# A change to a kernel

A Trainium2 kernel in Tile. Each change is traced through the code before it is run; then its result is given, and at the end why.

## The inputs

From the reference program:

~~~python
D_MODEL = 1024
BATCH = 1
SEQ = 1024
DEPTH = 1
DEC_BATCH = 8
DEC_SEQ = 16
PAST_LEN = 256
CHUNK = 64
SGU_CHUNK = 128
SGU_WIDTH = D_MODEL // 2
SGU_GROUPS = 4
SGU_GROUP_DIM = SGU_WIDTH // SGU_GROUPS
SB_HEADS = 8
SB_HEAD_DIM = 64
SB_WIDTH = SB_HEADS * SB_HEAD_DIM
MIX_WIDTH = SGU_WIDTH + SB_WIDTH
IN_WIDTH = 2 * SGU_WIDTH + 3 * SB_WIDTH
SB_Q_BLOCK = 128
N_MEM = 256
MEM_HEADS = 4
MEM_HEAD_DIM = D_MODEL // MEM_HEADS
D_FF = -(-8 * D_MODEL // (3 * 256)) * 256
EPS = 1e-6
kernel_name = 'hybrid_sgu_stickbreak_stream_step'
_drawn_inputs = setup_inputs
def setup_inputs(seed: int = 0) -> dict:
    key = jax.random.key(seed)
    ks = jax.random.split(key, 32)
    f32 = jnp.float32
    def nrm(k, shape, scale=1.0):
        return jax.random.normal(k, shape, f32) * scale
    def gain(k, shape):
        return 1.0 + 0.05 * jax.random.normal(k, shape, f32)
    L = DEPTH
    return {
        'x_prompt': nrm(ks[0], (BATCH, SEQ, D_MODEL)),
        'x_sample': nrm(ks[1], (DEC_BATCH, DEC_SEQ, D_MODEL)),
        'cache_sb_k': nrm(ks[2], (L, DEC_BATCH, PAST_LEN, SB_HEADS, SB_HEAD_DIM)),
        'cache_sb_v': nrm(ks[3], (L, DEC_BATCH, PAST_LEN, SB_HEADS, SB_HEAD_DIM)),
        'cache_mem_k': nrm(ks[4], (L, DEC_BATCH, N_MEM, MEM_HEADS, MEM_HEAD_DIM)),
        'cache_mem_v': nrm(ks[5], (L, DEC_BATCH, N_MEM, MEM_HEADS, MEM_HEAD_DIM)),
        'mem_prompt': nrm(ks[6], (BATCH, N_MEM, D_MODEL)),
        'ln_mix': gain(ks[7], (L, D_MODEL)),
        'w_in': nrm(ks[8], (L, D_MODEL, IN_WIDTH), D_MODEL ** -0.5),
        'g_sgu_v': gain(ks[9], (L, SGU_GROUPS, SGU_GROUP_DIM)),
        'w_sgu': nrm(ks[10], (L, SGU_GROUPS, SGU_CHUNK, SGU_CHUNK), SGU_CHUNK ** -0.5),
        'b_sgu': 1.0 + 0.01 * jax.random.normal(ks[11], (L, SGU_GROUPS, SGU_CHUNK), f32),
        'g_out_sgu': gain(ks[12], (L, SGU_WIDTH)),
        'g_out_sb': gain(ks[13], (L, SB_WIDTH)),
        'w_out': nrm(ks[14], (L, MIX_WIDTH, D_MODEL), MIX_WIDTH ** -0.5),
        'ln_mem': gain(ks[15], (L, D_MODEL)),
        'w_mq': nrm(ks[16], (L, D_MODEL, D_MODEL), D_MODEL ** -0.5),
        'w_mk': nrm(ks[17], (L, D_MODEL, D_MODEL), D_MODEL ** -0.5),
        'w_mv': nrm(ks[18], (L, D_MODEL, D_MODEL), D_MODEL ** -0.5),
        'w_mo': nrm(ks[19], (L, D_MODEL, D_MODEL), D_MODEL ** -0.5),
        'ln_ffn': gain(ks[20], (L, D_MODEL)),
        'w_ffn_gate': nrm(ks[21], (L, D_MODEL, D_FF), D_MODEL ** -0.5),
        'w_ffn_up': nrm(ks[22], (L, D_MODEL, D_FF), D_MODEL ** -0.5),
        'w_ffn_down': nrm(ks[23], (L, D_FF, D_MODEL), D_FF ** -0.5),
        'ln_final': gain(ks[24], (D_MODEL,)),
    }
def setup_inputs(seed=0):
    import zlib
    import numpy as np
    out = dict(_drawn_inputs(seed))
    spreads = {}
    factors = {'b_sgu': 8.0, 'ln_mem': 8.0}
    for name, (base, spread) in spreads.items():
        noise = np.random.default_rng([zlib.crc32(name.encode()), seed]).standard_normal(out[name].shape)
        drawn = base * np.exp(spread * noise) if base else spread * noise
        out[name] = __import__('jax').numpy.asarray(drawn.astype(out[name].dtype))
    for name, factor in factors.items():
        out[name] = (out[name] * factor).astype(out[name].dtype)
    return out
~~~

## The kernel

This version passes the check below. Parts that the changes do not touch are left out, as marked.

~~~python
import math
from contextlib import ExitStack
from itertools import chain, cycle, zip_longest
import concourse.bass as bass
import concourse.tile as tile
from concourse import bass_utils, mybir
from concourse._compat import with_exitstack
F32 = mybir.dt.float32
F32R = mybir.dt.float32r
AF = mybir.ActivationFunctionType
ALU = mybir.AluOpType
PSUM = bass.MemoryType.PSUM
DRAM = bass.MemoryType.DRAM
P = 128
D = 1024
KC = D // P
NT = 9
TOK = NT * P
NP = 1024
GRP = 384
NG = TOK // GRP
# ... lines 22 to 27 stand in the diff
NC_CONST = 128 + 128 + 128 + 16 + 2 + 8
@with_exitstack
def stream_step(ctx: ExitStack, tc: tile.TileContext, I, O, cst):
    nc = tc.nc
# ... lines 32 to 38 stand in the diff
    cur = {}
    def nm(s):
        uid[0] += 1
        return f"{s}_{uid[0]}"
    def banks(**tags):
        cur.clear()
# ... lines 45 to 51 stand in the diff
    ident = csb[:, 0:128]
    trilT = csb[:, 128:256]
    causal = csb[:, 256:384]
    causal_s = csb[:, 384:400]
    ones = csb[:, 400:402]
    own = csb[:, 402:410]
    mhalf = const.tile([P, 4], F32, name="mhalf")
    nc.gpsimd.memset(mhalf, -0.5)
    zero1 = const.tile([P, 1], F32, name="zero1")
    nc.gpsimd.memset(zero1, 0.0)
    gsb = const.tile([P, 4], F32, name="gsb")
    q_d = dram.tile([4, 2, P, TOK], F32, name="q_d")
    k_d = dram.tile([4, 2, P, TOK], F32, name="k_d")
    v_d = dram.tile([NP, 8, P], F32, name="v_d")
    oT_d = dram.tile([512, TOK], F32, name="oT_d")
    a_d = dram.tile([TOK, 512], F32, name="a_d")
    xa_d = dram.tile([TOK, D], F32, name="xa_d")
# ... lines 69 to 74 stand in the diff
    x_p = I["x_prompt"].rearrange("o t d -> (o t) d")
    x_s = I["x_sample"].rearrange("b q d -> (b q) d")
    y_p = O[0].rearrange("o t d -> (o t) d")
    y_s = O[1].rearrange("b q d -> (b q) d")
    k_p = O[2].rearrange("l b t h d -> (l b t) (h d)")
    v_p = O[3].rearrange("l b t h d -> (l b t) (h d)")
    mk_o = O[4].rearrange("l b t h d -> (l b t) (h d)")
    mv_o = O[5].rearrange("l b t h d -> (l b t) (h d)")
    k_s = O[6].rearrange("l b q h d -> (l b q) (h d)")
    v_s = O[7].rearrange("l b q h d -> (l b q) (h d)")
    sgv_s = O[8].rearrange("l b q g e -> (l b q) (g e)")
    csk = I["cache_sb_k"].rearrange("l b t h d -> (l b) t (h d)")
    csv = I["cache_sb_v"].rearrange("l b t h d -> (l b) t (h d)")
    cmk = I["cache_mem_k"].rearrange("l b t h d -> (l b) t (h d)")
    cmv = I["cache_mem_v"].rearrange("l b t h d -> (l b) t (h d)")
    w_in = I["w_in"].rearrange("l k n -> (l k) n")
    w_out = I["w_out"].rearrange("l k n -> (l k) n")
    w_mq = I["w_mq"].rearrange("l k n -> (l k) n")
    w_mk = I["w_mk"].rearrange("l k n -> (l k) n")
    w_mv = I["w_mv"].rearrange("l k n -> (l k) n")
    w_mo = I["w_mo"].rearrange("l k n -> (l k) n")
    w_g = I["w_ffn_gate"].rearrange("l k n -> (l k) n")
    w_u = I["w_ffn_up"].rearrange("l k n -> (l k) n")
    w_d = I["w_ffn_down"].rearrange("l k n -> (l k) n")
    def split(hi, lo, src, gain=None):
        if gain is not None:
            nc.scalar.activation(hi, src, AF.Copy, scale=gain)
            nc.vector.scalar_tensor_tensor(out=lo, in0=src, scalar=gain, in1=hi.bitcast(F32), op0=ALU.mult, op1=ALU.subtract)
            return
        nc.scalar.copy(hi, src)
        nc.vector.tensor_tensor(out=lo, in0=src, in1=hi.bitcast(F32), op=ALU.subtract)
    def mm3(out, lh, ll, rh, rl, first, last):
        nc.tensor.matmul(out, lhsT=lh, rhs=rh, start=first, stop=False)
        nc.tensor.matmul(out, lhsT=lh, rhs=rl, start=False, stop=False)
        nc.tensor.matmul(out, lhsT=ll, rhs=rh, start=False, stop=last)
    def bcast(pl, src, n, name):
        t = pl.tile([P, n], F32, name=name, bufs=1)
        nc.sync.dma_start(t, src.partition_broadcast(P))
        return t
    def inv_rms(ss, n=1):
        r = sm(n)
        nc.gpsimd.tensor_scalar(out=ss, in0=ss, scalar1=EPS, scalar2=None, op0=ALU.add)
        nc.gpsimd.tensor_tensor(out=r, in0=ss, in1=mhalf[:, :n], op=ALU.pow)
        return r
    def norm(npool, xt, gb, bufs=1):
        xs = npool.tile([P, D], F32, tag="xs", bufs=bufs, name=nm("xs"))
        ss = sm()
        nc.scalar.activation(xs, xt, AF.Square, scale=1.0 / 32, accum_out=ss)
        r = inv_rms(ss)
        nc.vector.scalar_tensor_tensor(out=xs, in0=xt, scalar=r, in1=gb, op0=ALU.mult, op1=ALU.mult)
        return xs
    def turn(xs, hT, i):
        g, c = divmod(i, 3)
        for half in range(2):
            tr = ps("tr", [P, 4, P])
            for j in range(4):
                kc = half * 4 + j
                nc.tensor.transpose(tr[:, j, :], xs[:, kc * P:(kc + 1) * P], ident)
            ks = slice(half * 4, half * 4 + 4)
            split(hT[g][0][:, ks, c * P:(c + 1) * P], hT[g][1][:, ks, c * P:(c + 1) * P], tr)
    def norm_T(npool, xt, gb, hT, i):
        turn(norm(npool, xt, gb), hT, i)
    def alloc_hT(pl, name):
        return [(pl.tile([P, KC, GRP], F32R, name=f"{name}h{g}"), pl.tile([P, KC, GRP], F32R, name=f"{name}l{g}"))
                for g in range(NG)]
    rawp = pool(ctx, "raw", bufs=3)
    wr = pool(ctx, "wr", bufs=4)
    def wtile(pl, src, shape):
        raw = rawp.tile(shape, F32, tag="raw", name=nm("raw"))
        nc.sync.dma_start(raw, src)
        h = pl.tile(shape, F32R, tag="w", name=nm("wh"))
        l = pl.tile(shape, F32R, tag="w", name=nm("wl"))
        split(h, l, raw)
        return h, l
    def wcols(pl, w, c0):
        return wtile(pl, w[:, c0:c0 + P].rearrange("(k p) n -> p k n", p=P), [P, KC, P])
    stB = ctx.enter_context(ExitStack())
    bhp = pool(stB, "b_h", bufs=2, side="right")
    vhls, qls, got = [], [], {}
    def head_in(h):
        e, c2 = h % 2, h // 2
        if e == 0:
            ql = bhp.tile([P, NP], F32R, tag="ql", name=nm("ql"))
            nc.sync.dma_start(ql.bitcast(F32), q_d[c2, 1, :, 0:NP])
            qls.append(ql)
        es = slice(e * 64, e * 64 + 64)
        qhh = bhp.tile([P, NP], F32R, tag="qhh", name=nm("qhh"))
        khl = bhp.tile([P, NP], F32R, tag="khl", name=nm("khl"))
        for n in range(2):
            half = slice(n * 64, n * 64 + 64)
            nc.sync.dma_start(khl[half].bitcast(F32), k_d[c2, n ^ e, es, 0:NP])
            nc.sync.dma_start(qhh[half].bitcast(F32), q_d[c2, 0, es, 0:NP])
        if e == 0:
            vhl = bhp.tile([P, 8, 2, P], F32R, tag="vhl", name=nm("vhl"))
            nc.sync.dma_start(vhl.bitcast(F32), v_d[:, h:h + 2, :].rearrange("(n p) e d -> p n e d", p=P))
            vhls.append(vhl)
        got[h] = qhh, qls[-1], khl, vhls[-1]
    with ExitStack() as st:
        banks(acc=(1, 2), tr=(3, 4), z=(5, 6))
        hp = pool(st, "a_h")
        hT = alloc_hT(hp, "ha")
        w2 = pool(st, "a_w", bufs=6)
        sp = pool(st, "a_sgu")
        bt = sp.tile([P, 2, 4], F32, name="bt")
        wsT = sp.tile([P, 2, 4, P], F32, name="wsT")
        stA = ExitStack()
        npool = pool(stA, "a_n", bufs=2)
        ap = pool(stA, "a_s", bufs=2)
        wcount = [0]
        def wgroup(w, c0):
            got = []
            for k in range(4):
                pl = wr if wcount[0] % 5 < 2 else w2
                wcount[0] += 1
                got.append(wtile(pl, w[k * 256:(k + 1) * 256, c0:c0 + 512].rearrange("(j p) n -> p j n", p=P), [P, 2, 512]))
            return got
        def tok_mm(i, wg):
            g, c = divmod(i, 3)
            acc = ps("acc", [P, 512])
            for kc in range(KC):
                wh, wl = wg[kc // 2]
                mm3(acc, hT[g][0][:, kc, c * P:(c + 1) * P], hT[g][1][:, kc, c * P:(c + 1) * P],
                    wh[:, kc % 2, :], wl[:, kc % 2, :], kc == 0, kc == KC - 1)
            return acc
        def x_in(i):
            xt = npool.tile([P, D], F32, tag="xt", name=nm("xt"))
            nc.sync.dma_start(xt, rows(x_p, x_s, i))
            return xt
        cold = npool.tile([P, D], F32, tag="xs", bufs=2, name="cold")
        nc.vector.memset(cold[:, 0:512], 0.0)
        for n in range(4):
            nc.tensor.matmul(ps("acc", [P, 512]), lhsT=cold[:, 0:P], rhs=cold[:, 0:512], start=True, stop=True)
        xt = x_in(0)
        gmix = bcast(npool, I["ln_mix"].rearrange("l d -> (l d)"), D, "gmix")
        nc.sync.dma_start(csb, cst)
        xs = norm(npool, xt, gmix, 2)
        turn(xs, hT, 0)
        wg = wgroup(w_in, 1536)
        xs = norm(npool, x_in(1), gmix, 2)
        turn(xs, hT, 1)
        for i in range(NT):
            if i + 2 < NT:
                xs = norm(npool, x_in(i + 2), gmix, 2)
            acc = tok_mm(i, wg)
            if i + 2 < NT:
                turn(xs, hT, i + 2)
            ko = ap.tile([P, 512], F32, tag="ko", name=nm("ko"))
            nc.scalar.copy(ko, acc)
            nc.scalar.dma_start(rows(k_p, k_s, i), ko)
            tr = ps("tr", [P, 4, P])
# ... lines 225 to 230 left out
        wg = wgroup(w_in, 2048)
        for i in range(NT):
            acc = tok_mm(i, wg)
# ... lines 234 to 236 left out
            if i < 8:
                vt = rawp.tile([P, 8, 2, 64], F32R, tag="raw", name=nm("vt"))
                split(vt[:, :, 0], vt[:, :, 1], acc.rearrange("p (h d) -> p h d", h=8))
                nc.gpsimd.dma_start(v_d[i * P:(i + 1) * P], vt.rearrange("p h n d -> p h (n d)").bitcast(F32))
        for c in range(4):
            wh, wl = wcols(w2 if c in (0, 3) else wr, w_in, 1024 + c * P)
            for g in range(NG):
                acc = ps("acc", [P, GRP])
# ... lines 245 to 251 left out
        wg = wgroup(w_in, 512)
        ap = pool(st, "a_g", bufs=2)
        nc.sync.dma_start(gsb, I["g_out_sb"].rearrange("l (c p) -> p (l c)", p=P))
        gv = bcast(sp, I["g_sgu_v"].rearrange("l g e -> (l g e)"), 512, "gv")
# ... lines 256 to 258 left out
        wsr = rawp.tile([P, 2, 4, P], F32, tag="raw", name="wsr")
# ... lines 260 to 267 left out
            tr = ps("tr", [P, 4, P])
# ... lines 269 to 273 left out
        def sgu_v(i):
            acc = tok_mm(i, wg)
# ... lines 276 to 280 left out
            ss = sm(4)
# ... lines 282 to 300 left out
        wg = wgroup(w_in, 0)
        for i in range(NT):
            acc = tok_mm(i, wg)
# ... lines 304 to 311 left out
            ss = sm()
# ... lines 313 to 319 left out
    with ExitStack() as st:
        banks(acc=(1, 2), z=(5, 6, 7), tr=(3, 4), av=(0,), first=(0, 7))
        mp = pool(st, "bm_c", bufs=2)
        kp = pool(st, "bs_k")
        cp = pool(st, "bs_c")
        sp = pool(st, "b_s", bufs=4)
        w2 = pool(st, "bm_w", bufs=4)
# ... lines 327 to 337 left out
        def sticks(w, zmm, right=None):
# ... lines 339 to 358 left out
        def pair(h, c, got):
            sh = {}
            spans = [(512, 2 * c), (0, 2 * c)] if c >= 2 else [(0, 2 * c)]
            for part, (s, _) in enumerate(spans):
                for qb in (2 * c, 2 * c + 1):
                    e = (qb + 1) * P if part == 0 else 512
                    yield chunk(h, c, qb, s, e, part, len(spans) - 1, sh, got)
        def chunk(h, c, qb, s, e, part, last, sh, got):
# ... lines 367 to 385 left out
            tr = ps("tr", [P, 4, P])
# ... lines 387 to 395 left out
            for j in range(n):
                lo = P if part == 0 and j == n - 1 else 0
# ... lines 398 to 411 left out
        def streams_in():
            for t, src in ((qsr, q_d), (ksr, k_d)):
                lo = tp.tile([P, 4, 256], F32R, tag="ath", name=nm("lo"))[:, :, 0:P].bitcast(F32)
# ... lines 415 to 436 left out
                tr = ps("tr", [P, 4, P])
# ... lines 438 to 454 left out
            tr = ps("tr", [P, 2, P])
            for n in range(2):
                tp_(tr[:, n, :], a[:, n * P:(n + 1) * P], ident)
            at = kp.tile([P, 2, P], F32, tag="at", name=nm("at"))
# ... lines 459 to 461 left out
            av = ps("tr", [P, 4, 32])
# ... lines 463 to 474 left out
            tr = ps("tr", [P, P])
# ... lines 476 to 483 left out
                av = ps("tr", [P, B, 2, Q])
# ... lines 485 to 493 left out
        def mem_load(j):
            raw = rawp.tile([P, 2, 512], F32, tag="raw", name=nm("raw"))
            if j < 16:
                w, _, half = sets[j // 4]
# ... lines 498 to 503 left out
        def mem_split(j, raw, pend):
            pl = cwp if j >= 20 else wr if j % 2 else w2
            hl = [pl.tile([P, 2, 512], F32R, tag="w", name=nm("mw")) for _ in range(2)]
# ... lines 507 to 510 left out
        raws, ws, pend, held = {}, {}, [], []
        def memory():
            for half in range(2):
                for n in range(2):
                    tr = ps("first", [P, 4, P])
                    for j in range(4):
                        kc = half * 4 + j
                        tp_(tr[:, j, :], mrs[n][:, kc * P:(kc + 1) * P], ident)
                    ks = slice(half * 4, half * 4 + 4)
                    hi, lo = mTh[:, ks, n * P:(n + 1) * P], mTl[:, ks, n * P:(n + 1) * P]
# ... lines 521 to 533 left out
            for j in range(16):
                if j % 4 == 0:
                    accs = [ps("acc", [P, 512]) for _ in range(2)]
# ... lines 537 to 539 left out
                for n in range(2):
# ... lines 541 to 544 left out
                    for i in range(2):
                        kc = 2 * k + i
# ... lines 547 to 552 left out
                if k == 3:
                    _, dst, half = sets[j // 4]
# ... lines 555 to 559 left out
        def merge_a():
            xs = mp.tile([P, 2, D], F32, tag="mt", name="xs2")
            aT = mp.tile([P, 2, 2, 4, P], F32R, tag="mt", name="aT2")
            def load(i):
                ar = mp.tile([P, 512], F32, tag="mo", name=nm("ar"))
                nc.sync.dma_start(ar, a_d[i * P:(i + 1) * P, :])
                xt = xs[:, i % 2]
                nc.sync.dma_start(xt, rows(x_p, x_s, i))
                return i, ar, xt
            def prep(i, ar, xt):
                tr = ps("tr", [P, 4, P])
                for c in range(4):
                    tp_(tr[:, c, :], ar[:, c * P:(c + 1) * P], ident)
                ah, al = aT[:, i % 2, 0], aT[:, i % 2, 1]
                split(ah, al, tr)
                return xt, ah, al
            ins = [load(0), load(1)]
# ... lines 577 to 584 left out
            for i in range(NT):
                xt, ah, al = cur
# ... lines 587 to 590 left out
                for half in range(2):
                    pa = ps("acc", [P, 512])
# ... lines 593 to 604 left out
                    hs = slice(half * 512, (half + 1) * 512)
# ... lines 606 to 638 left out
            mr = rawp.tile([P, D], F32, tag="raw", name=f"mr{n}")
            nc.sync.dma_start(mr, mem[n * P:(n + 1) * P, :])
            mrs.append(mr)
        raws[0] = mem_load(0)
# ... lines 643 to 658 left out
        for _ in fill:
# ... lines 660 to 662 left out
    with stD:
        stH = ExitStack()
        hp = pool(stH, "d_h", side="right")
        hT = alloc_hT(hp, "hd")
        with ExitStack() as st:
            banks(acc=(5, 6), tr=(3, 7))
            npool = pool(st, "c_n", bufs=3)
            cp = pool(st, "c_s", bufs=2)
            gmem = bcast(npool, I["ln_mem"].rearrange("l d -> (l d)"), D, "gmem")
            def merge_load(i):
                xt = npool.tile([P, D], F32, tag="xt", name=nm("xt"))
                nc.sync.dma_start(xt, xa_d[i * P:(i + 1) * P, :])
                return xt
            def merge_in(i, xt):
                orr = cp.tile([P, 4, P], F32, tag="or", name=nm("or"))
                nc.sync.dma_start(orr, oT_d[:, i * P:(i + 1) * P].rearrange("(c p) t -> p c t", p=P))
                oh = cp.tile([P, 4, P], F32R, tag="oh", name=nm("oh"))
                ol = cp.tile([P, 4, P], F32R, tag="ol", name=nm("ol"))
# ... lines 681 to 685 left out
                sp_ = ps("tr", [P, 2])
                nc.tensor.matmul(sp_, lhsT=sq1, rhs=ones, start=True, stop=True)
                ss = sm()
                nc.vector.tensor_copy(ss, sp_[:, 0:1])
                return i, xt, oh, ol, inv_rms(ss)
            def merge(i, xt, oh, ol, rb):
                for half in range(2):
                    hs = slice(half * 512, (half + 1) * 512)
                    pb = ps("acc", [P, 512])
# ... lines 695 to 700 left out
            wo = [ws[20 + c] for c in range(4)]
            ins = [merge_in(0, loaded[0])]
# ... lines 703 to 712 left out
        banks(acc=(1, 4), z=(2,), tr=(0, 7), pv=(5,), ss=(3,), ov=(6,))
        stL = ctx.enter_context(ExitStack())
        qp = pool(stL, "d_q", bufs=4)
        kp = pool(stL, "d_k")
        ap = pool(stL, "d_a", bufs=2)
        zp = pool(stL, "e_z")
        sk = pool(stL, "e_k", bufs=2)
# ... lines 720 to 725 left out
        def queries(h):
            got = []
            for dc in range(2):
                wh, wl = wcols(wr, w_mq, (2 * h + dc) * P)
                qr = qp.tile([P, TOK], F32, tag="qr", name=nm("qr"))
                for g in range(NG):
                    acc = ps("acc", [P, GRP])
                    for kc in range(KC):
                        mm3(acc, wh[:, kc, :], wl[:, kc, :], hT[g][0][:, kc, :], hT[g][1][:, kc, :], kc == 0, kc == KC - 1)
                    nc.scalar.activation(qr[:, g * GRP:(g + 1) * GRP], acc, AF.Copy, scale=0.0625)
                got.append(qr)
            return got
        def split_blocks(t, j, src):
            v = t[:, j].rearrange("p g (b w) -> p g b w", w=W)
            split(v[:, :, :, 0:Q], v[:, :, :, 64:64 + Q], src.rearrange("p (g b q) -> p g b q", g=2, b=4))
        def flat(t):
            return t.rearrange("p n k -> p (n k)")
        def keys(pl, kr):
            tr = ps("tr", [P, 2, 2, P])
            for dc in range(2):
                for n in range(2):
                    nc.tensor.transpose(tr[:, dc, n, :], kr[:, n, dc * P:(dc + 1) * P], ident)
            kth = pl.tile([P, 2, 2, P], F32R, tag="kth", name=nm("kth"))
            ktl = pl.tile([P, 2, 2, P], F32R, tag="ktl", name=nm("ktl"))
            split(kth, ktl, tr)
            return kth, ktl
        def values(pl, vr):
            vh = pl.tile([P, 2, 256], F32R, tag="vh", name=nm("vh"))
            vl = pl.tile([P, 2, 256], F32R, tag="vl", name=nm("vl"))
            split(vh, vl, vr)
            return vh, vl
        def pairs(src, cs):
            for b in range(0, B, 2):
                r = sk.tile([P, 2, 2, 256], F32, tag="raw", name=nm("raw"))
                nc.sync.dma_start(r, src[b:b + 2, :, cs].rearrange("b (n p) d -> p b n d", p=P))
                yield b, r[:, 0]
                yield b + 1, r[:, 1]
        def softmax(pl, s_, np_):
            r = slice(0, np_)
            nmx, tot, rc = sm(2), sm(2), sm(2)
            nc.vector.tensor_reduce(out=nmx[r], in_=s_[r], axis=mybir.AxisListType.X, op=ALU.max, negate=True)
            p = pl.tile([P, 2, 256], F32, tag="p", name=nm("p"))
            for t in range(2):
                nc.scalar.activation(p[r, t], s_[r, t], AF.Exp, bias=nmx[r, t:t + 1], accum_out=tot[r, t:t + 1])
            nc.vector.reciprocal(out=rc[r], in_=tot[r])
            for t in range(2):
                nc.vector.tensor_scalar(out=p[r, t], in0=p[r, t], scalar1=rc[r, t:t + 1], scalar2=None, op0=ALU.mult)
            return p
        def prompt_head(h, qr):
            cs = slice(h * 256, (h + 1) * 256)
            r = rawp.tile([P, 2, 2, 256], F32, tag="raw", name=nm("raw"))
            nc.sync.dma_start(r[:, 0], mk_o[:, cs].rearrange("(n p) d -> p n d", p=P))
            nc.sync.dma_start(r[:, 1], mv_o[:, cs].rearrange("(n p) d -> p n d", p=P))
            kth, ktl = keys(kp, r[:, 0])
            vh, vl = values(kp, r[:, 1])
            for c in range(4):
                qh = ap.tile([P, 2, 256], F32R, tag="qh", name=nm("qh"))
                ql = ap.tile([P, 2, 256], F32R, tag="ql", name=nm("ql"))
                for dc in range(2):
                    split(qh[:, dc], ql[:, dc], qr[dc][:, c * 256:(c + 1) * 256])
                s_ = ps("z", [P, 2, 256])
                for t in range(2):
                    ts_ = slice(t * P, (t + 1) * P)
                    for dc in range(2):
                        mm3(s_[:, t], qh[:, dc, ts_], ql[:, dc, ts_], flat(kth[:, dc]), flat(ktl[:, dc]), dc == 0, dc == 1)
                p = softmax(ap, s_, P)
                tr = ps("tr", [P, 2, 2, P])
                for n in range(2):
                    for t in range(2):
                        nc.tensor.transpose(tr[:, n, t], p[:, t, n * P:(n + 1) * P], ident)
                pth = ap.tile([P, 2, 256], F32R, tag="pth", name=nm("pth"))
                ptl = ap.tile([P, 2, 256], F32R, tag="ptl", name=nm("ptl"))
                split(pth, ptl, tr.rearrange("p n t k -> p n (t k)"))
                ov = ps("pv", [P, 2, 256])
                for dc in range(2):
                    ds_ = slice(dc * P, (dc + 1) * P)
                    for n in range(2):
                        mm3(ov[:, dc, :], vh[:, n, ds_], vl[:, n, ds_], pth[:, n, :], ptl[:, n, :], n == 0, n == 1)
                oe = ap.tile([P, 2, 256], F32, tag="oe", bufs=1, name=nm("oe"))
                nc.scalar.copy(oe, ov)
                nc.scalar.dma_start(omT_d[c][cs, :].rearrange("(c p) t -> p c t", p=P), oe)
                yield
        lo_, hi_ = slice(0, 64), slice(64, 128)
        def fold(src, tag):
            t = sa.tile([P, 2, 256], F32, tag="t", name=nm("t"))
            nc.scalar.copy(t[lo_], src[hi_])
            d = sa.tile([P, 2, 256], F32, tag=tag, name=nm(tag))
            nc.vector.tensor_tensor(out=d[lo_], in0=src[lo_], in1=t[lo_], op=ALU.add)
            return d
        def stream_head(h, qr):
            cs = slice(h * 256, (h + 1) * 256)
            for dc in range(2):
                split_blocks(qm, dc, qr[dc][:, NP:TOK])
            ss = ps("ss", [P, 2, 256])
            for b, kr in pairs(cmk, cs):
                kt = keys(sk, kr)
                g, b4 = divmod(b, 4)
                for dc in range(2):
                    for n in range(2):
                        nc.tensor.matmul(ss[:, g], lhsT=qm[:, dc, g, b4 * P:(b4 + 1) * P], rhs=flat(kt[n][:, dc]),
                                         start=b4 == 0 and dc == 0 and n == 0, stop=b4 == 3 and dc == 1 and n == 1)
                if b % 4 == 3:
                    yield
            p = softmax(sa, fold(ss, "s"), 64)
            tr = ps("tr", [P, 2, P])
            for n in range(2):
                for g in range(2):
                    nc.tensor.transpose(tr[:, n, g * 64:(g + 1) * 64], p[lo_, g, n * P:(n + 1) * P], ident[lo_, lo_])
            for n in range(2):
                split_blocks(pm, n, tr[:, n])
            ov = ps("ov", [P, 2, 256])
            for b, vr in pairs(cmv, cs):
# ... lines 838 to 843 left out
                if b % 4 == 3:
                    yield
            oe = fold(ov, "s")
            tr = ps("tr", [P, 2, P])
            for dc in range(2):
                for g in range(2):
                    nc.tensor.transpose(tr[:, dc, g * 64:(g + 1) * 64], oe[lo_, g, dc * P:(dc + 1) * P], ident[lo_, lo_])
            ot = sa.tile([P, 2, P], F32, tag="ot", name=nm("ot"))
            nc.vector.tensor_copy(ot, tr)
            nc.sync.dma_start(omT_d[4][cs, :].rearrange("(c p) t -> p c t", p=P), ot)
        qr = queries(0)
        stW, wo = ExitStack(), []
        for h in range(4):
            if h == 3:
                stH.close()
                wp = pool(stW, "f_w", bufs=12, side="right")
            for c, _ in enumerate(zip_longest(prompt_head(h, qr), stream_head(h, qr))):
                if h == 3 and c < 3:
                    wo += [wtile(wp, w_mo[k * P:(k + 1) * P, :], [P, D]) for k in (2 * c, 2 * c + 1)]
            if h < 3:
# ... lines 864 to 943 stand in the diff
                hs = slice(half * 512, (half + 1) * 512)
                if half == 0:
                    nc.vector.scalar_tensor_tensor(out=xr[i][:, hs], in0=xr[i][:, hs], scalar=r, in1=gfin[:, hs], op0=ALU.mult, op1=ALU.mult)
                    nc.sync.dma_start(rows(y_p, y_s, i)[:, hs], xr[i][:, hs])
# ... lines 948 to 976 stand in the diff
        "ln_mem", "w_mq", "w_mk", "w_mv", "w_mo", "ln_ffn", "w_ffn_gate", "w_ffn_up", "w_ffn_down", "ln_final"]
_OUTS = [(1, 1024, 1024), (8, 16, 1024), (1, 1, 1024, 8, 64), (1, 1, 1024, 8, 64), (1, 1, 256, 4, 256),
         (1, 1, 256, 4, 256), (1, 8, 16, 8, 64), (1, 8, 16, 8, 64), (1, 8, 16, 4, 128)]
def _constants():
    import numpy as np
    p = np.arange(P)
    c = np.zeros((P, NC_CONST), np.float32)
    c[:, 0:128] = p[:, None] == p[None, :]
    c[:, 128:256] = p[:, None] <= p[None, :]
    c[:, 256:384] = np.where(p[None, :] >= p[:, None], -1e30, 0.0)
    c[:, 384:400] = np.where(np.arange(Q)[None, :] >= (p % Q)[:, None], -1e30, 0.0)
    c[:, 400:402] = 1.0
    c[:, 402:410] = p[:, None] // Q == np.arange(B)[None, :]
    return c
def kernel(**inputs):
    import numpy as np
    import concourse.bacc as bacc
    from concourse.bass_utils import run_bass_kernel_spmd
    nc = bacc.Bacc("TRN2", target_bir_lowering=False, num_devices=1)
    arrays, args = {}, {}
    for name in _INS:
        a = np.ascontiguousarray(inputs[name])
        arrays[f"in_{name}_dram"] = a
        args[name] = nc.dram_tensor(f"in_{name}_dram", a.shape, mybir.dt.from_np(a.dtype), kind="ExternalInput").ap()
    c = _constants()
    arrays["in_constants_dram"] = c
    cst = nc.dram_tensor("in_constants_dram", c.shape, F32, kind="ExternalInput").ap()
    outs = [nc.dram_tensor(f"out_{i}_dram", s, F32, kind="ExternalOutput").ap() for i, s in enumerate(_OUTS)]
# ... lines 1005 to 1008 left out
~~~

## The check

Each version is built for the chip and then run in the instruction-level simulator with its race detector on. The run must end, and the outputs must be finite and agree with the reference within bounds. A version can fail by a data race, a semaphore race, a deadlock, NaN or inf, wrong values, a read of memory that it has not written, or a refusal by the build. The simulator fills memory that was never written with NaN and refuses most reads of bytes that still belong to an earlier tile. Tile gives a tile its slot at its first write; tiles of one tag take their slots in the order in which the code first writes them, while other ready work may be reordered; a deadlock over slots is found when the kernel is built. The race detector takes semaphore waits and drains, with what follows from them, as order. Queue order serves between TensorE's matmuls and transposes, except in the row-tile case below; on another engine it does not order a compute instruction's write after an earlier compute instruction's read, whatever the distance. It also counts as data races, when nothing orders them, two engines on one PSUM bank and 32-partition quadrant, reads included; two matmuls from different row tiles of one tiling mode into one bank and quadrant; and two Pool instructions in which different Q7 cores both read or both write the same 16 partitions, the cores being counted from each operand's start partition. A wait on an engine's compute instruction covers its earlier compute instructions. Most reads of SBUF or PSUM bytes last written under another tensor's name are refused, padding included.

## Change 1, to the kernel above

~~~diff
--- before.py
+++ after.py
@@ -22,6 +22,9 @@
 EPS = 1e-6
 FF = 2816
 NF = FF // P
+HF = NF // 2
+TH = TOK // 2
+TN = TH // 2
 B = 8
 Q = 16
 PAST = 256
@@ -32,7 +35,8 @@
     def pool(stack, name, bufs=1, **kw):
         return stack.enter_context(tc.tile_pool(name=name, bufs=bufs, reuse_waits="tile", **kw))
     const = ctx.enter_context(tc.tile_pool(name="const", bufs=1))
-    psum = ctx.enter_context(tc.tile_pool(name="psum", bufs=1, space=PSUM))
+    stP = ctx.enter_context(ExitStack())
+    psum = [stP.enter_context(tc.tile_pool(name="psum", bufs=1, space=PSUM))]
     small = ctx.enter_context(tc.tile_pool(name="small", bufs=8))
     dram = ctx.enter_context(tc.tile_pool(name="scratch", bufs=1, space=DRAM))
     uid = [0]
@@ -45,7 +49,7 @@
         cur.update({t: cycle(n) for t, n in tags.items()})
     def ps(tag, shape):
         n = next(cur[tag])
-        return psum.tile(shape, F32, tag=f"bank{n}", name=nm(tag))
+        return psum[0].tile(shape, F32, tag=f"bank{n}", name=nm(tag))
     def sm(n=1):
         return small.tile([P, n], F32, tag=f"sm{n}", name=nm("sm"))
     csb = const.tile([P, NC_CONST], F32, name="csb")
@@ -69,6 +73,7 @@
     mix_d = dram.tile([TOK, 512], F32, name="mix_d")
     x1_d = dram.tile([TOK, D], F32, name="x1_d")
     x2_d = dram.tile([TOK, D], F32, name="x2_d")
+    hid_d = dram.tile([NF, P, TOK], F32, name="hid_d")
     omT_d = [dram.tile([D, 256 if c < 4 else P], F32, name=f"omT_d{c}") for c in range(5)]
     def rows(p_ap, s_ap, i):
         return p_ap[i * P:(i + 1) * P, :] if i < 8 else s_ap
@@ -864,80 +869,253 @@
                 qr = queries(h + 1)
         stL.close()
     with ExitStack() as stE:
-        with stW, ExitStack() as st:
-            banks(acc=(1, 4), tr=(2, 5))
-            cp = pool(st, "f_s", bufs=2, side="right")
-            xpool = pool(st, "f_x", bufs=3, side="right")
-            hp = pool(stE, "f_h")
-            hT = alloc_hT(hp, "hf")
-            npool = pool(st, "f_n", side="right")
-            gffn = bcast(npool, I["ln_ffn"].rearrange("l d -> (l d)"), D, "gffn")
-            wo += [wtile(wr, w_mo[k * P:(k + 1) * P, :], [P, D]) for k in (6, 7)]
-            def out_in(i):
-                tsl = slice(i * P, (i + 1) * P)
-                orr = rawp.tile([P, KC, P], F32, tag="raw", name=nm("or"))
-                src = omT_d[i // 2][:, (i % 2) * P:(i % 2 + 1) * P].rearrange("(c p) t -> p c t", p=P)
-                for cs in (slice(0, 6), slice(6, KC)):
-                    nc.sync.dma_start(orr[:, cs], src[:, cs])
-                xt = xpool.tile([P, D], F32, tag="xt", name=nm("xt"))
-                nc.sync.dma_start(xt, x1_d[tsl, :])
-                oh = cp.tile([P, KC, P], F32R, tag="oh", name=nm("oh"))
-                ol = cp.tile([P, KC, P], F32R, tag="ol", name=nm("ol"))
-                for cs in (slice(0, 6), slice(6, KC)):
-                    split(oh[:, cs], ol[:, cs], orr[:, cs])
-                return i, xt, oh, ol
-            def out_mm(i, xt, oh, ol):
-                for half in range(2):
-                    hs = slice(half * 512, (half + 1) * 512)
-                    pa = ps("acc", [P, 512])
-                    for c in range(KC):
-                        mm3(pa, oh[:, c, :], ol[:, c, :], wo[c][0][:, hs], wo[c][1][:, hs], c == 0, c == KC - 1)
-                    nc.vector.tensor_tensor(out=xt[:, hs], in0=pa, in1=xt[:, hs], op=ALU.add)
-                nc.gpsimd.dma_start(x2_d[i * P:(i + 1) * P, :], xt)
-            ins = [out_in(0)]
-            for i in range(NT):
-                if i + 1 < NT:
-                    ins.append(out_in(i + 1))
-                out_mm(*ins[i])
-                if i:
-                    norm_T(npool, ins[i - 1][1], gffn, hT, i - 1)
-            norm_T(npool, ins[-1][1], gffn, hT, NT - 1)
-        banks(acc=(3, 6), z=(0, 7), tr=(2, 5, 1, 4))
-        uw_ = pool(stE, "g_w", bufs=4)
-        fp = pool(stE, "g_f", bufs=2)
-        dp = pool(stE, "g_d", bufs=4)
-        xp = pool(stE, "g_x")
-        gfin = bcast(xp, I["ln_final"], D, "gfin")
+        stP.close()
+        psum[0] = stE.enter_context(tc.tile_pool(name="psum_pairs", bufs=1, space=PSUM))
+        stN, stS, stG = ExitStack(), ExitStack(), ExitStack()
+        slots = pool(stE, "f_h", bufs=10)
+        def slot(shape, name):
+            return slots.tile(shape, F32R, tag="h", name=name)
+        def pair(n):
+            return psum[0].tile([P, 2, 512], F32, tag=f"pair{n}", name=nm("pp"))
+        cp = pool(stS, "f_s", bufs=2, side="right")
+        b11, b21, b22 = ([slot([P, 4, TH], f"{t}{n}") for n in range(2)] for t in ("b11", "b21", "b22"))
+        t1, t2, t3, t4 = (slots.tile([P, 4, TH], F32, tag="h", name=f"t{n}") for n in range(1, 5))
+        xpool = pool(stN, "f_x", bufs=3)
+        npool = pool(stN, "f_n")
+        gffn = bcast(npool, I["ln_ffn"].rearrange("l d -> (l d)"), D, "gffn")
+        wo += [wtile(wr, w_mo[k * P:(k + 1) * P, :], [P, D]) for k in (6, 7)]
+        def out_in(i):
+            tsl = slice(i * P, (i + 1) * P)
+            orr = rawp.tile([P, KC, P], F32, tag="raw", name=nm("or"))
+            src = omT_d[i // 2][:, (i % 2) * P:(i % 2 + 1) * P].rearrange("(c p) t -> p c t", p=P)
+            for cs in (slice(0, 6), slice(6, KC)):
+                nc.sync.dma_start(orr[:, cs], src[:, cs])
+            xt = xpool.tile([P, D], F32, tag="xt", name=nm("xt"))
+            nc.sync.dma_start(xt, x1_d[tsl, :])
+            oh = cp.tile([P, KC, P], F32R, tag="oh", name=nm("oh"))
+            ol = cp.tile([P, KC, P], F32R, tag="ol", name=nm("ol"))
+            for cs in (slice(0, 6), slice(6, KC)):
+                split(oh[:, cs], ol[:, cs], orr[:, cs])
+            return i, xt, oh, ol
+        def out_mm(i, xt, oh, ol):
+            acc = pair(i % 2)
+            for half in range(2):
+                hs = slice(half * 512, (half + 1) * 512)
+                pa = acc[:, half]
+                for c in range(KC):
+                    mm3(pa, oh[:, c, :], ol[:, c, :], wo[c][0][:, hs], wo[c][1][:, hs], c == 0, c == KC - 1)
+                nc.vector.tensor_tensor(out=xt[:, hs], in0=pa, in1=xt[:, hs], op=ALU.add)
+            nc.gpsimd.dma_start(x2_d[i * P:(i + 1) * P, :], xt)
+        def turn_halves(xs, i):
+            n0 = min(max(TH - i * P, 0), P)
+            c0, c1 = slice(i * P, i * P + n0), slice(i * P + n0 - TH, (i + 1) * P - TH)
+            both = pair(2 + i % 2).rearrange("p h (j t) -> p h j t", j=4)
+            sub = ALU.subtract
+            for half in range(2):
+                tr = both[:, half]
+                for j in range(4):
+                    kc = half * 4 + j
+                    nc.tensor.transpose(tr[:, j, :], xs[:, kc * P:(kc + 1) * P], ident)
+                if n0:
+                    hi, lo = (b11, b21)[half]
+                    split(hi[:, :, c0], lo[:, :, c0], tr[:, :, 0:n0])
+                if n0 < P and half == 0:
+                    t = t1[:, :, c1]
+                    nc.vector.tensor_tensor(out=t, in0=tr[:, :, n0:P], in1=b11[0][:, :, c1].bitcast(F32), op=sub)
+                    nc.vector.tensor_tensor(out=t, in0=t, in1=b11[1][:, :, c1].bitcast(F32), op=sub)
+            if n0 < P:
+                new = both[:, 1, :, n0:P]
+                nc.vector.tensor_tensor(out=t2[:, :, c1], in0=new, in1=t1[:, :, c1], op=sub)
+                split(b22[0][:, :, c1], b22[1][:, :, c1], new)
+                for out, b, eng in ((t3, b11, nc.vector), (t4, b21, nc.gpsimd)):
+                    t = out[:, :, c1]
+                    for m in range(2):
+                        x, y = t if m else t2[:, :, c1], b[m][:, :, c1].bitcast(F32)
+                        if out is t3:
+                            eng.tensor_tensor(out=t, in0=x, in1=y, op=sub)
+                        else:
+                            eng.tensor_tensor(out=t, in0=y, in1=x, op=ALU.add if m else sub)
+        ins = [out_in(0)]
+        for i in range(NT):
+            if i + 1 < NT:
+                ins.append(out_in(i + 1))
+            out_mm(*ins[i])
+            if i:
+                turn_halves(norm(npool, ins[i - 1][1], gffn), i - 1)
+        stS.close()
+        stW.close()
+        cp = pool(stG, "g_c", side="right")
+        w2 = pool(stG, "g_w", bufs=1, side="right")
+        sp = pool(stG, "g_s", side="right")
+        vp = [pool(stG, "g_p", side="right")]
+        right = {1: b11, 2: b21, 3: b22}
+        ORDER = (1, 5, 6, 2, 7, 3, 4)
+        EDGE = (1, 2, 3, 5, 6, 7, 4)
+        PAIRS = (1, 0, 3, 2)
+        count = [0, 0]
+        def left(w, f, order):
+            raws = []
+            for g in (f, f + HF):
+                raw = rawp.tile([P, KC, P], F32, tag="raw", name=nm("raw"))
+                nc.sync.dma_start(raw, w[:, g * P:(g + 1) * P].rearrange("(k p) n -> p k n", p=P))
+                raws.append(raw)
+            a11, a12, a21, a22 = (raws[i][:, 4 * j:4 * j + 4] for i in range(2) for j in range(2))
+            s = {}
+            def sum_(n, x, y, op):
+                s[n] = sp.tile([P, 4, P], F32, tag=f"s{n}", name=nm("s"))
+                nc.gpsimd.tensor_tensor(out=s[n], in0=x, in1=y, op=op)
+            for n in order:
+                if n in (3, 5) and not s:
+                    sum_(5, a21, a22, ALU.add)
+                    sum_(6, s[5], a11, ALU.subtract)
+                    sum_(7, a11, a21, ALU.subtract)
+                    sum_(3, a12, s[6], ALU.subtract)
+                src = {1: a11, 2: a12, 4: a22}.get(n, s.get(n))
+                pl = wr if count[0] % 5 else w2
+                count[0] += 1
+                hl = pl.tile([P, 2, 4, P], F32R, tag="w", name=nm("wg"))
+                split(hl[:, 0], hl[:, 1], src)
+                yield n, hl
+        def frames(n):
+            hi = cp.tile([P, 4, TH], F32R, name=f"c{n}h")
+            lo = cp.tile([P, 4, TH], F32R, name="c5l") if n == 5 else slot([P, 4, TH], f"c{n}l")
+            for c in range(4):
+                split(hi[:, c], lo[:, c], {5: t1, 6: t2, 7: t3, 4: t4}[n][:, c])
+            right[n] = hi, lo
+        def bank_pair():
+            n = count[1] % 4
+            count[1] += 1
+            return pair(PAIRS[n])[:, :, 0:TN]
+        units = [(w, f) for f in range(HF) for w in (w_g, w_u)]
+        def order_of(u):
+            return EDGE if u in (0, len(units) - 1) else ORDER
+        def lefts():
+            for u, (w, f) in enumerate(units):
+                for n, hl in left(w, f, order_of(u)):
+                    yield n, hl
+        src = lefts()
+        ready = []
+        LA = 3
+        def vt(tag, bufs=1):
+            return vp[tag != "p1"].tile([P, TH], F32, tag=tag, bufs=bufs, name=nm(tag)).rearrange("p (n t) -> p n t", n=2)
+        gates = []
+        def block(u, c):
+            w, f = units[u]
+            if w is w_g:
+                if not gates:
+                    gates.append(slots.tile([P, 4, TH], F32, tag="h", name=nm("g")))
+                gv = gates[-1][:, c[0] * 2 + c[1]].rearrange("p (n t) -> p n t", n=2)
+                return gv, lambda: nc.scalar.activation(gv, gv, AF.Silu)
+            t = vt("t", 2)
+            def product():
+                g = gates[-1][:, c[0] * 2 + c[1]]
+                gv = g.rearrange("p (n t) -> p n t", n=2)
+                nc.vector.tensor_tensor(out=gv, in0=t, in1=gv, op=ALU.mult)
+                nc.scalar.dma_start(hid_d[f + c[0] * HF, :, c[1] * TH:(c[1] + 1) * TH], g)
+            return t, product
+        def add(out, x, y, eng=nc.vector):
+            eng.tensor_tensor(out=out, in0=x, in1=y, op=ALU.add)
+        def multiply(n):
+            m, hl = ready.pop(0)
+            assert m == n
+            acc = bank_pair()
+            rh, rl = right[n]
+            for c in range(4):
+                for k, (a, b) in enumerate(((0, rh), (0, rl), (1, rh))):
+                    for h in range(2):
+                        nc.tensor.matmul(acc[:, h], lhsT=hl[:, a, c], rhs=b[:, c, h * TN:(h + 1) * TN],
+                                         start=c == 0 and k == 0, stop=c == 3 and k == 2)
+            return acc
+        def refill(n):
+            while len(ready) < n and (nxt := next(src, None)) is not None:
+                ready.append(nxt)
+        def load(f):
+            hr = []
+            for g in range(2):
+                t = xp[0].tile([P, TH], F32, tag="x", name=nm("hr"))
+                nc.sync.dma_start(t, hid_d[f, :, g * TH:(g + 1) * TH])
+                hr.append(t)
+            raw = rawp.tile([P, D], F32, tag="raw", name=nm("raw"))
+            nc.sync.dma_start(raw, w_d[f * P:(f + 1) * P, :])
+            return hr, raw
+        def prep(hr, raw):
+            h = slot([P, 2, TOK], nm("hid"))
+            for g in range(2):
+                gs = slice(g * TH, (g + 1) * TH)
+                split(h[:, 0, gs], h[:, 1, gs], hr[g])
+            w = slot([P, 2, D], nm("wd"))
+            split(w[:, 0], w[:, 1], raw)
+            return h, w
+        order = [f + i * HF for f in range(HF) for i in range(2)]
+        chunks = [order[0:2]] + [order[2 + 4 * c:6 + 4 * c] for c in range(5)]
+        have = []
+        xp = []
+        for u in range(len(units)):
+            part = {}
+            if units[u][0] is w_g:
+                gates.clear()
+            end = u == len(units) - 1
+            for k, n in enumerate(order_of(u)):
+                if u == 0 and k == 0:
+                    refill(3)
+                    part[1] = vt("p1", 2)
+                    nc.scalar.copy(part[1], multiply(1))
+                    part[2] = multiply(2)
+                    turn_halves(norm(npool, ins[-1][1], gffn), NT - 1)
+                    stN.close()
+                    vp.append(pool(stG, "g_v", side="right"))
+                    xp.append(pool(stE, "g_x", bufs=6))
+                    frames(5)
+                    continue
+                if u == 0 and k == 1:
+                    continue
+                refill(4)
+                if u == 0 and n in (3, 5, 6):
+                    frames({3: 6, 5: 7, 6: 4}[n])
+                acc = multiply(n)
+                if n in (1, 5):
+                    part[n] = vt(f"p{n}", 2 if n == 1 else 1)
+                    nc.scalar.copy(part[n], acc)
+                elif n == 2:
+                    part[2] = acc
+                elif n == 6:
+                    part[6] = vt("u")
+                    add(part[6], acc, part[1])
+                elif n == 7:
+                    part[7] = vt("w")
+                    add(part[7], acc, part[6])
+                    out, then = block(u, (1, 1))
+                    add(out, part[7], part[5], nc.gpsimd)
+                    then()
+                elif n == 3:
+                    part[3] = acc
+                elif n == 4:
+                    out, then = block(u, (1, 0))
+                    add(out, acc, part[7])
+                    then()
+                if 2 in part and (6 in part or u == 0 or end):
+                    out, then = block(u, (0, 0))
+                    add(out, part.pop(2), part[1])
+                    then()
+                if 3 in part and 6 in part and (7 in part or end or u == 0):
+                    out, then = block(u, (0, 1))
+                    add(out, part.pop(3), part[5])
+                    add(out, out, part[6], nc.gpsimd)
+                    then()
+                if end and k == 3:
+                    loads = [load(f) for f in chunks[0]]
+                if end and k in (4, 5):
+                    have.append(prep(*loads[k - 4]))
+        stG.close()
+        xpool = pool(stE, "h_x", side="right")
+        jp = pool(stE, "h_j", bufs=2, side="right")
+        gfin = xpool.tile([P, D], F32, name="gfin")
         xr = []
         for i in range(NT):
-            t = xp.tile([P, D], F32, name=f"xr{i}")
-            nc.sync.dma_start(t, x2_d[i * P:(i + 1) * P, :])
+            t = xpool.tile([P, D], F32, name=f"xr{i}")
+            nc.gpsimd.dma_start(t, x2_d[i * P:(i + 1) * P, :])
             xr.append(t)
-        def down(fs, last=False):
-            ws = [wtile(dp, w_d[f * P:(f + 1) * P, :], [P, D]) for f, _ in fs]
-            for i in range(NT):
-                tsl = slice(i * P, (i + 1) * P)
-                for half in range(2):
-                    hs = slice(half * 512, (half + 1) * 512)
-                    pd = ps("tr", [P, 512])
-                    for n, ((f, hid), (dh, dl)) in enumerate(zip(fs, ws)):
-                        mm3(pd, hid[0][:, tsl], hid[1][:, tsl], dh[:, hs], dl[:, hs], n == 0, n == len(fs) - 1)
-                    nc.vector.tensor_tensor(out=xr[i][:, hs], in0=pd, in1=xr[i][:, hs], op=ALU.add)
-                    if last:
-                        if half == 0:
-                            junk = uw_.tile([P, D], F32, tag="w", name=nm("junk"))
-                            ss = sm(2)
-                        nc.scalar.activation(junk[:, hs], xr[i][:, hs], AF.Square, scale=1.0 / 32, accum_out=ss[:, half:half + 1])
-                if last:
-                    if sums:
-                        final(i - 1, *sums.pop())
-                    tot, r = sm(), sm()
-                    nc.gpsimd.tensor_scalar(out=tot, in0=ss[:, 0:1], scalar1=ss[:, 1:2], scalar2=EPS, op0=ALU.add, op1=ALU.add)
-                    nc.gpsimd.tensor_tensor(out=r, in0=tot, in1=mhalf[:, 0:1], op=ALU.pow)
-                    nc.vector.tensor_tensor(out=junk[:, hs], in0=xr[i][:, hs], in1=gfin[:, hs], op=ALU.mult)
-                    sums.append((r, junk))
-                elif i % 3 == 2:
-                    yield
+        nc.gpsimd.dma_start(gfin, I["ln_final"].partition_broadcast(P))
         sums = []
         def final(i, r, xg):
             for half in range(2):
@@ -948,29 +1126,36 @@
                 else:
                     nc.scalar.activation(xr[i][:, hs], xg[:, hs], AF.Copy, scale=r)
                     nc.scalar.dma_start(rows(y_p, y_s, i)[:, hs], xr[i][:, hs])
-        hids = []
-        for f in range(NF):
-            gw = wcols(wr if f else uw_, w_g, f * P)
-            uw = wcols(uw_, w_u, f * P)
-            hid = [fp.tile([P, TOK], F32R, tag=f"hid{n}", name=nm("hid")) for n in range(2)]
-            dn = down([hids.pop()]) if hids and f < NF - 1 else None
-            for g in range(NG):
-                gs = slice(g * GRP, (g + 1) * GRP)
-                pg = ps("acc", [P, GRP])
-                for kc in range(KC):
-                    mm3(pg, gw[0][:, kc, :], gw[1][:, kc, :], hT[g][0][:, kc, :], hT[g][1][:, kc, :], kc == 0, kc == KC - 1)
-                pu = ps("z", [P, GRP])
-                for kc in range(KC):
-                    mm3(pu, uw[0][:, kc, :], uw[1][:, kc, :], hT[g][0][:, kc, :], hT[g][1][:, kc, :], kc == 0, kc == KC - 1)
-                sg = fp.tile([P, GRP], F32, tag="sg", name=nm("sg"))
-                nc.scalar.activation(sg, pg, AF.Silu)
-                nc.vector.tensor_tensor(out=sg, in0=pu, in1=sg, op=ALU.mult)
-                split(hid[0][:, gs], hid[1][:, gs], sg)
-                if dn:
-                    next(dn)
-            hids.append((f, hid))
-        for _ in down(hids, True):
-            pass
+        for c, fs in enumerate(chunks):
+            last = c == len(chunks) - 1
+            todo = [] if last else list(chunks[c + 1])
+            now, have, loads = have, [], []
+            for i in range(NT):
+                tsl = slice(i * P, (i + 1) * P)
+                if todo and i % 2 == 0:
+                    loads.append(load(todo.pop(0)))
+                pp = pair((c * NT + i) % 4)
+                for half in range(2):
+                    hs = slice(half * 512, (half + 1) * 512)
+                    pd = pp[:, half]
+                    for n, (hid, wd) in enumerate(now):
+                        mm3(pd, hid[:, 0, tsl], hid[:, 1, tsl], wd[:, 0, hs], wd[:, 1, hs], n == 0, n == len(now) - 1)
+                    nc.vector.tensor_tensor(out=xr[i][:, hs], in0=pd, in1=xr[i][:, hs], op=ALU.add)
+                    if last:
+                        if half == 0:
+                            junk = jp.tile([P, D], F32, tag="w", name=nm("junk"))
+                            ss = sm(2)
+                        nc.scalar.activation(junk[:, hs], xr[i][:, hs], AF.Square, scale=1.0 / 32, accum_out=ss[:, half:half + 1])
+                if loads and i % 2 == 1:
+                    have.append(prep(*loads.pop(0)))
+                if last:
+                    if sums:
+                        final(i - 1, *sums.pop())
+                    tot, r = sm(), sm()
+                    nc.gpsimd.tensor_scalar(out=tot, in0=ss[:, 0:1], scalar1=ss[:, 1:2], scalar2=EPS, op0=ALU.add, op1=ALU.add)
+                    nc.gpsimd.tensor_tensor(out=r, in0=tot, in1=mhalf[:, 0:1], op=ALU.pow)
+                    nc.vector.tensor_tensor(out=junk[:, hs], in0=xr[i][:, hs], in1=gfin[:, hs], op=ALU.mult)
+                    sums.append((r, junk))
         final(NT - 1, *sums.pop())
 _INS = ["x_prompt", "x_sample", "cache_sb_k", "cache_sb_v", "cache_mem_k", "cache_mem_v", "mem_prompt",
         "ln_mix", "w_in", "g_sgu_v", "w_sgu", "b_sgu", "g_out_sgu", "g_out_sb", "w_out",
~~~

### Trace

1. The diff, hunk by hunk.
 - Constants: `HF` = 11, `TH` = 576, `TN` = 288.
 - `psum` becomes a one-element list whose pool can be closed. DRAM tile `hid_d` [22, 128, 1152] is new.
 - Output projection: PSUM pairs (tag `pair{n}`, two banks each), pool `f_h` with one tag `h` of 10 slots, `turn_halves` writing b11, b21, b22 and t1 to t4.
 - Gate and up: seven products per unit, `frames`, `block`, `left`, pools `g_c`, `g_w`, `g_s`, `g_p`, `g_v`, `g_x`.
 - Down projection: `load`, `prep`, chunks of 2 and 4 rows, results added into `xr`.

2. PSUM. `stP.close()` comes before `psum_pairs` opens. A pair is [128, 2, 512] F32 = 4096 B, two banks; four pairs fill the 16 KiB of a partition. `acc[:, half]` is exactly one bank, and `bank_pair` cuts each half to 288 columns, so a group's `start` clears only its own bank. Closed by the shape `[P, 2, 512]`.

3. `turn_halves` at the boundary. For i = 4, n0 = min(max(576 − 512, 0), 128) = 64. c0 = 512:576 and c1 = 512+64−576 = 0 to 64. For i = 8, n0 = 0, c1 = 448:576. For i = 0 only c0 is used, and c1 is unused because `n0 < P` is false. The subtraction for t1 at i = 4 reads b11 columns 0:64, written at i = 0. The indices close.
 Operands: every `tensor_tensor` reading `tr` or `new` has one PSUM input and an SBUF second input. The t4 work on `nc.gpsimd` reads t2, b21 and t4, all SBUF. Legal for these engines.

4. Space during the projection, per partition.
 - `raw` 3 × 4096 = 12288 and `wr` 4 × 4096 = 16384.
 - `f_h` 10 × (4 × 576 × 4 = 9216) = 92160.
 - `f_s` two tags × 2 × 4096 = 16384 and `f_w` 12 × 4096 = 49152.
 - `f_x` 12288, `f_n` 8192.
 - Constants and `small`, about 2528.
 The sum is 209376 against the about 208 KiB that the Trainium skill's page "SBUF — State Buffer" gives as usable; about 3,500 remain.
 After `stN.close()`: base 12288 + 16384 + 2528 + 92160 = 123360. `g_c` has c5h, c5l, c6h, c7h, c4h = 46080; `g_w` 4096; `g_s` 4 × 2048 = 8192; `g_p` 2 × 2304 = 4608; `g_v` 5 × 2304 = 11520; `g_x` 6 × 2304 = 13824. The total is 211680, so about 1,200 remain. It fits on the printed lines.

5. Does any Strassen-type operand get lost? `right` first holds 1: b11, 2: b21, 3: b22, and each is read by `multiply(1)`, `multiply(2)`, `multiply(3)` in every unit up to u = 21. So the six b slots stay live through all 22 units. Right operands 5, 6, 7, 4 come from `frames`, made from t1, t2, t3, t4. This sets the count for tag `h`: 6 + 4 = 10 once the projection is done, with none spare.

6. What else takes a slot of tag `h` during u = 0? `lo = cp.tile([P, 4, TH], F32R, name="c5l") if n == 5 else slot([P, 4, TH], f"c{n}l")`: c5l does not, while c6l, c7l and c4l do. `gates.append(slots.tile([P, 4, TH], F32, tag="h", name=nm("g")))`: the gate tile does too. The order of first writes therefore matters, since tiles of one tag are first written in code order.

7. Run u = 0 with `EDGE` = (1, 2, 3, 5, 6, 7, 4).
 - k = 0: `part[1]` copied, `part[2] = multiply(2)`, last `turn_halves`, `frames(5)`, `continue`. `frames(5)` is the last reader of t1. Live: b × 6, t2, t3, t4 = 9, one slot free.
 - k = 1: `continue`.
 - k = 2, n = 3: `frames({3: 6, 5: 7, 6: 4}[n])` is `frames(6)`. c6l takes the free slot (10 live). Its four splits end the reads of t2, leaving 9 live: b × 6, t3, t4, c6l.
 - Still k = 2: `part[3] = acc`, then `if 2 in part and (6 in part or u == 0 or end):` is true by `u == 0`. `block(0, (0, 0))` finds `gates` empty and creates g; `add(out, part.pop(2), part[1])` writes it first. Live: b × 6, t3, t4, c6l, g = 10.
 - k = 3, n = 5: `frames(7)` runs `split(hi[:, c], lo[:, c], ...t3[:, c])`. The first write of c7l needs an eleventh slot.

8. Could a slot become free for c7l? Each of the ten is tested.
 - b11, b21, b22: read by later units (step 5).
 - c6l: read by `multiply(6)` at k = 4 of u = 0 and in each later unit.
 - g: block (0,1) at n = 6, block (1,1) at n = 7 and block (1,0) at n = 4 write it, and `product` of u = 1 reads it.
 - t4: read by `frames(4)`, whose c4l is first written after c7l in the same tag.
 - t3: read by `split` for c = 0 as `tensor_tensor(out=lo, in0=src, ...)`, the very instruction that writes c7l first, and by c = 1, 2, 3 after it.
 So t3 is released only after c7l has been written, and c7l can be written only after a release.

9. Could reordering save it, by letting c7l and c4l go before g? With that order the count would be c7l at 10, t3 out at 9, c4l at 10, t4 out at 9, then g at 10, which fits. But g's first write stands in the code before `frames(7)`, and first writes of one tag keep code order. The matmul of product 3 and the add for g depend on nothing later, so g does get its slot first. The cycle is closed on every schedule.

10. Remaining places, briefly. PSUM pairs of u = 0 go 1, 0, then 2 for the last turn, then 3, 2, 1, 0; `part[2]` in pair 0 is consumed at n = 3, before n = 7 takes pair 0, and `part[3]` in pair 3 is consumed at n = 6. No fault there. `wr` (4) plus `g_w` (1) give five weight slots against four entries in `ready`. `hid_d` is written in 11 × 2 × 2 pieces covering all 22 rows and both halves, each row before `load` reads it; the first chunk is rows 0 and 11, while the last unit writes 10 and 21. That also closes. `gfin` and `xr` are each loaded by DMA before use.

11. Weighing. Spaces are tight but fit, indices and operands close, and no unordered access was found. The gate tile's early first write at n = 3 of u = 0 takes the slot that c7l needs, and c7l's own source t3 holds the next one. The forecast is a deadlock over the slots of tag `h`, found when the kernel is built.

Verdict before the run: it deadlocks (chance of passing: 6 in 100).

### Result

The version deadlocked.

~~~text
DeadlockException: Deadlock detected!
Tile wg_1944_10099 (needed by I-10100, InstTensorCopy from kernel.py::109) is waiting for a slot of tag 'w' of pool 'g_w' (bufs=1); all of that tag's slots are held by wg_1924_9901.
Tile raw_1957_10223 (needed by I-10224, InstDMACopy from kernel.py::960) is waiting for a slot of tag 'raw' of pool 'raw' (bufs=3); all of that tag's slots are held by raw_1930_9982, raw_1931_9984, raw_1956_10221.
Tile c7l_9946 (needed by I-9948, InstTensorTensor from kernel.py::110) is waiting for a slot of tag 'h' of pool 'f_h' (bufs=10); all of that tag's slots are held by b110_8984, b111_8985, b210_8986, b211_8987, b220_8988, b221_8989, c6l_9905, g_1926_9939, t3_8992, t4_8993.
Tile pp_1951_10162 (needed by I-10163, InstMatmult from kernel.py::1026) is waiting for a slot of tag 'pair0' of pool 'psum_pairs' (bufs=1); all of that tag's slots are held by pp_1940_10040.
Tile p5_1949_10157 (needed by I-10158, InstTensorCopy from kernel.py::1078) is waiting for a slot of tag 'p5' of pool 'g_v' (bufs=1); all of that tag's slots are held by p5_1929_9980.
Tile wg_1953_10189 (needed by I-10190, InstTensorCopy from kernel.py::109) is waiting for a slot of tag 'w' of pool 'wr' (bufs=4); all of that tag's slots are held by wg_1927_9942, wg_1942_10069, wg_1947_10129, wg_1950_10159.
Tile pp_1967_10270 (needed by I-10271, InstMatmult from kernel.py::1026) is waiting for a slot of tag 'pair1' of pool 'psum_pairs' (bufs=1); all of that tag's slots are held by pp_1948_10132.
If the tiles on a line above must be live at the same time, raise bufs= for their tag or give some of them another tag.
  line 1190, in kernel: with tile.TileContext(nc) as tc:
~~~

## Trying a fix

Steps 7 to 9 found it. The message's `f_h` line matches: `c7l_9946` wants a tag `h` slot, all 10 held by six b tiles, `c6l_9905`, `g_1926_9939`, `t3_8992`, `t4_8993`. `g` must first be written after `c7l` and `c4l`, whose frames free t3 and t4.

~~~diff
--- before.py
+++ after.py
@@ -1071,6 +1071,7 @@
                     continue
                 refill(4)
-                if u == 0 and n in (3, 5, 6):
-                    frames({3: 6, 5: 7, 6: 4}[n])
+                if u == 0 and n == 3:
+                    for m in (6, 7, 4):
+                        frames(m)
                 acc = multiply(n)
                 if n in (1, 5):
~~~

Nine `h` tiles are live before `frames(6)`. Then c6l takes the tenth slot, c7l takes t2's, c4l takes t3's and `g` takes t4's, so the count never passes 10. No tile is added and no total grows. The frames need only t2, t3 and t4, complete after the last turn. The other waits in the message follow from the stopped unit. What stays open is a fault in the long tail, or the accuracy of the seven-product form. Chance of passing: 77 in 100.

The patched version passed the check.

The run confirms that this order of first writes builds and that the rest passes; the patched version was not run on a chip. The patch cures the fault for the check and leaves the seven-product form whole. It gives up the spreading of `frames(7)` and `frames(4)` over n = 5 and n = 6. By the same count, delaying block (0, 0) of unit 0 until `part[6]` exists would also keep tag `h` within its 10 slots.

## Why change 1 failed

The rule that decides the case comes from the check's text: a tag's slots are granted at first write, in code order, so a tile written early cannot yield its turn to the tiles whose writes would free a slot. Before the change nothing depended on this here, since `alloc_hT` gave each part of the right operand a tile of its own and no gate tile shared a tag with them.

On a chip. The build stops while the instructions are being ordered, so no program exists and nothing reaches a chip.

The trace in hindsight. Steps 7 to 9 decided it. One step is false: step 10 says the pairs of unit 0 go "1, 0, then 2 for the last turn, then 3, 2, 1, 0", which omits product 4; the seven products use 1, 0, 3, 2, 1, 0, 3, with the turn on pair 2. Its finding stands, since `part[3]` leaves pair 3 at n = 6, before product 4. Recounted, the space totals 209376 and 211680 hold on the printed lines, with the small tiles padded to 32 bytes and any pool of a left-out part assumed closed. The patched version shows that step 9's order, with g last, builds. No second fault showed.

To carry over. When a change makes several tiles share one tag with no spare slot, list the first writes in code order with the live count after each, above all where a special first iteration moves one tile's first write ahead of the tiles that replace their own sources.
